# A change to a kernel

A Trainium2 kernel in Tile. Each change is traced through the code before it is run; then its result is given, and at the end why.

## The inputs

From the reference program:

~~~python
D_MODEL = 1024
BATCH = 1
SEQ = 256
DEPTH = 1
MOBA_HEADS = 8
MOBA_HEAD_DIM = 64
MOBA_WIDTH = MOBA_HEADS * MOBA_HEAD_DIM
MOBA_ROT_DIM = MOBA_HEAD_DIM // 4
MOBA_BLOCK = 256
MOBA_TOPK = 3
MOBA_Q_CHUNK = 128
MLA_HEADS = 8
MLA_NOPE = 64
MLA_ROPE = 32
MLA_V = 64
MLA_Q_LORA = 384
MLA_KV_LORA = 256
MLA_WIDTH = MLA_HEADS * MLA_V
MLA_Q_BLOCK = 128
ROPE_THETA = 500000.0
D_FF = 4 * D_MODEL
EPS = 1e-6
IN_WIDTH = 3 * MOBA_WIDTH + MLA_Q_LORA + MLA_KV_LORA + MLA_ROPE + 2 * D_MODEL
kernel_name = "hybrid_moba_mla_gated_block"
_drawn_inputs = setup_inputs
def setup_inputs(seed: int = 0) -> dict:
    key = jax.random.key(seed)
    ks = jax.random.split(key, 20)
    f32 = jnp.float32
    def w(k, shape, fan_in):
        return jax.random.normal(k, shape, f32) * (fan_in ** -0.5)
    def gain(k, n):
        return 1.0 + 0.1 * jax.random.normal(k, (DEPTH, n), f32)
    x = jax.random.normal(ks[0], (BATCH, SEQ, D_MODEL), f32)
    offsets = jax.random.randint(ks[1], (BATCH, 1), 0, 4096)
    positions = (offsets + jnp.arange(SEQ)[None, :]).astype(jnp.int32)
    return {
        "x": x,
        "positions": positions,
        "g_pre_mix": gain(ks[2], D_MODEL),
        "w_in": w(ks[3], (DEPTH, D_MODEL, IN_WIDTH), D_MODEL),
        "b_gate": 0.01 * jax.random.normal(ks[4], (DEPTH, 2 * D_MODEL), f32),
        "g_q_norm": gain(ks[5], MLA_Q_LORA),
        "w_uq": w(ks[6], (DEPTH, MLA_Q_LORA, MLA_HEADS * (MLA_NOPE + MLA_ROPE)), MLA_Q_LORA),
        "g_kv_norm": gain(ks[7], MLA_KV_LORA),
        "w_ukv": w(ks[8], (DEPTH, MLA_KV_LORA, MLA_HEADS * (MLA_NOPE + MLA_V)), MLA_KV_LORA),
        "w_branch_a": w(ks[9], (DEPTH, MOBA_WIDTH, D_MODEL), MOBA_WIDTH),
        "w_branch_b": w(ks[10], (DEPTH, MLA_WIDTH, D_MODEL), MLA_WIDTH),
        "w_out": w(ks[11], (DEPTH, D_MODEL, D_MODEL), D_MODEL),
        "g_post_mix": gain(ks[12], D_MODEL),
        "g_pre_mlp": gain(ks[13], D_MODEL),
        "w_up": w(ks[14], (DEPTH, D_MODEL, D_FF), D_MODEL),
        "w_down": w(ks[15], (DEPTH, D_FF, D_MODEL), D_FF),
        "g_post_mlp": gain(ks[16], D_MODEL),
    }
def setup_inputs(seed=0):
    import zlib
    import numpy as np
    out = dict(_drawn_inputs(seed))
    spreads = {}
    factors = {'b_gate': 8.0}
    for name, (base, spread) in spreads.items():
        noise = np.random.default_rng([zlib.crc32(name.encode()), seed]).standard_normal(out[name].shape)
        drawn = base * np.exp(spread * noise) if base else spread * noise
        out[name] = __import__('jax').numpy.asarray(drawn.astype(out[name].dtype))
    for name, factor in factors.items():
        out[name] = (out[name] * factor).astype(out[name].dtype)
    return out
~~~

## The kernel

This version passes the check below.

~~~python
import math
from contextlib import ExitStack
import numpy as np
import concourse.bass as bass
import concourse.tile as tile
from concourse import mybir
from concourse._compat import with_exitstack
F32 = mybir.dt.float32
F32R = mybir.dt.float32r
BF16 = mybir.dt.bfloat16
I32 = mybir.dt.int32
AF = mybir.ActivationFunctionType
OP = mybir.AluOpType
P = 128
D = 1024
S = 256
NT = S // P
KD = D // P
H = 8
DH = 64
QLORA, KVLORA, ROPE = 384, 256, 32
NOPE, DV = 64, 64
DQ = NOPE + ROPE
DFF = 4096
NF = DFF // P
EPS = 1e-6
C_Q, C_K, C_V, C_CQ, C_CKV, C_G = 0, 512, 1024, 1536, 1920, 2208
UNIT = 1024
PAIR = 2048
NEG = -1e30
WARM = 4
WARM_UP = 8
LAG = 2
QUOTA_A, QUOTA_B = 1900, 1900
ROW, SKEW = 512, 88
PLAIN = (0, 5, 10, 14, 15)
BEHIND = 3
THETA = 500000.0
INV_FREQ = [THETA ** (-(i * (2.0 / 32))) for i in range(16)]
TWO_PI = 2.0 * math.pi
PI_HI = 6.28125
PI_MID = 1.9340515136718750e-03
PI_LO = TWO_PI - PI_HI - PI_MID
MAGIC = 1.5 * 2.0 ** 23
PI_IN = 3.1415925
def _blocks():
    def a_blocks(key, w, n0, n1, nk, step):
        return [(f"{key}{k}", [(w, k, min(nk, k + step), n0, n1)]) for k in range(0, nk, step)]
    plan = []
    plan += [(f"q{k}", [("x_t", k, k + 1, 0, S)][:k] + [("w_in", k, k + 1, C_Q, C_K)]) for k in range(KD)]
    plan += a_blocks("cq", "w_in", C_CQ, C_CKV, KD, 2)
    plan += a_blocks("ckv", "w_in", C_CKV, C_G, KD, 3)
    for key, c in (("k", C_K), ("v", C_V)):
        plan += a_blocks(key, "w_in", c, c + 512, KD, 2)
    plan += a_blocks("uqr", "w_uqr", 0, H * ROPE, 3, 3)
    for i in range(2):
        plan += a_blocks(f"uq{i}_", "w_uqn", i * 256, (i + 1) * 256, 3, 3)
    plan += a_blocks("uk", "w_uk", 0, 512, 2, 2)
    plan += a_blocks("uv", "w_uv", 0, 512, 2, 2)
    for m in range(KD):
        for br in range(2):
            c = C_G + br * D + m * P
            plan.append((f"g{m}_{br}", [("w_in", 0, KD, c, c + P)]))
    for m in range(KD):
        c = (m * P, (m + 1) * P)
        plan.append((f"br{m}", [("w_branch_a", 0, 4, *c), ("w_branch_b", 0, 4, *c)]))
    plan += a_blocks("out", "w_out", 0, D, KD, 1)
    plan += a_blocks("upA", "w_up", 0, WARM * P, KD, PAIR // (WARM * P))
    for f in range(WARM, NF, 2):
        plan.append((f"up{f}", [("w_up", 0, KD, (f + j) * P, (f + j + 1) * P) for j in range(2)]))
    for f in range(0, NF, 2):
        plan.append((f"down{f}", [("w_down", f + j, f + j + 1, n * 512, (n + 1) * 512)
                                  for j in range(2) for n in (1, 0)]))
    return plan
def _block_table():
    table, off = {}, 0
    for key, parts in _blocks():
        width = sum((k1 - k0) * (n1 - n0) for _, k0, k1, n0, n1 in parts)
        table[key] = (off, width)
        off += P * width
    return table, off
def layout(inputs):
    a = {k: np.asarray(v) for k, v in inputs.items()}
    w = {k: a[k][0] for k in ("w_in", "w_branch_a", "w_branch_b", "w_out", "w_up", "w_down")}
    w["x_t"] = a["x"][0].T
    uq = a["w_uq"][0].reshape(QLORA, H, DQ)
    w["w_uqn"] = uq[:, :, :NOPE].reshape(QLORA, H * NOPE)
    w["w_uqr"] = uq[:, :, NOPE:].reshape(QLORA, H * ROPE)
    ukv = a["w_ukv"][0].reshape(KVLORA, H, NOPE + DV)
    w["w_uk"] = ukv[:, :, :NOPE].reshape(KVLORA, H * NOPE)
    w["w_uv"] = ukv[:, :, NOPE:].reshape(KVLORA, H * DV)
    blocks = []
    for _, parts in _blocks():
        cols = []
        for name, k0, k1, n0, n1 in parts:
            v = w[name][k0 * P:k1 * P, n0:n1].reshape(k1 - k0, P, n1 - n0)
            cols.append(v.transpose(1, 0, 2).reshape(P, -1))
        blocks.append(np.concatenate(cols, axis=1).reshape(-1))
    def columns(v):
        return v.reshape(-1, P).T
    return {
        "x": np.ascontiguousarray(a["x"][0]),
        "pos_col": np.ascontiguousarray(columns(a["positions"][0])),
        "xt": np.concatenate(
            [columns(a[k][0]) for k in ("g_pre_mix", "g_q_norm", "g_kv_norm", "g_pre_mlp", "b_gate")]
            + [a["x"][0].T[:P]], axis=1),
        "g_post": np.ascontiguousarray(np.concatenate([a["g_post_mix"], a["g_post_mlp"]], axis=0)),
        "weights": np.concatenate(blocks),
    }
@with_exitstack
def block_kernel(ctx: ExitStack, tc: tile.TileContext, x, xt, pos_col, g_post_in, weights, out):
    nc = tc.nc
    table, _ = _block_table()
    keep = ctx.enter_context(tc.tile_pool(name="keep", bufs=1))
    ctx.enter_context(tc.tile_pool(name="edge", bufs=1, side="right")).tile([P, 120], F32, name="edge")
    first_half, attention_part = ExitStack(), ExitStack()
    late, wts = (first_half.enter_context(tc.tile_pool(name=n, bufs=b, side="right"))
                 for n, b in (("late", 1), ("wts", 5)))
    att = attention_part.enter_context(tc.tile_pool(name="att", bufs=1))
    acc = ctx.enter_context(tc.tile_pool(name="acc", bufs=4, space=bass.MemoryType.PSUM))
    wk = ctx.enter_context(tc.tile_pool(name="wk", bufs=4, space=bass.MemoryType.PSUM))
    def acc_tile():
        return acc.tile([P, 512], F32, name="acc", tag="acc")
    def wk_tile():
        return wk.tile([P, 512], F32, name="wk", tag="wk")
    def after(later, earlier):
        tc.add_manual_dep(later.ins, earlier.ins.name,
                          mybir.DependencyInfo(mybir.DependencyClass.NoSync, mybir.DependencyReason.DATA),
                          reason="order")
    last_split = []
    def unit(key, skew=0):
        off, width = table[key]
        raw = wts.tile([P, UNIT], F32, name="raw", tag="raw", bufs=6)[:, :width]
        nc.sync.dma_start(raw, weights[off:off + P * width].rearrange("(p c) -> p c", c=width))
        return halves_of(raw, skew)
    def halves_of(raw, skew=0):
        hi, lo = (wts.tile([P, UNIT + ROW // 4], F32R, name=n, tag=n)[:, skew // 4:skew // 4 + raw.shape[-1]]
                  for n in ("whi", "wlo"))
        last_split[:] = nc.scalar.activation(hi, raw, AF.Copy), nc.vector.tensor_tensor(lo, raw, hi, op=OP.subtract)
        return hi, lo
    def mm3(ps, a_hi, a_lo, b_hi, b_lo, first, last, a_lo_last=False):
        nc.tensor.matmul(ps, a_hi, b_hi, start=first, stop=False)
        for i in range(2):
            a, b = (a_lo, b_hi) if a_lo_last == (i == 1) else (a_hi, b_lo)
            nc.tensor.matmul(ps, a, b, start=False, stop=last and i == 1)
    NCOL = 8 + 3 + 2 + 8 + 16
    front = keep.tile([P, NCOL + S], F32, name="front")
    cols = front[:, :NCOL]
    pos_i = keep.tile([P, NT], I32, name="pos_i")
    nc.gpsimd.dma_start(pos_i, pos_col)
    G_PRE, G_Q, G_KV, G_MLP, B_GATE = 0, 8, 11, 13, 21
    def col(base, i):
        return cols[:, base + i:base + i + 1]
    ones = keep.tile([P, P], F32, name="ones")
    nc.gpsimd.memset(ones, 1.0)
    ident = keep.tile([P, P], F32, name="ident")
    nc.gpsimd.affine_select(ident, ones, pattern=[[-1, P]], base=0, channel_multiplier=1,
                            compare_op=OP.is_equal, fill=0.0)
    inv_freq = att.tile([P, 16], F32, name="inv_freq")
    for i in range(16):
        nc.gpsimd.memset(inv_freq[:, i:i + 1], INV_FREQ[i])
    mask = att.tile([P, 2 * P], F32, name="mask")
    nc.gpsimd.memset(mask, 0.0)
    nc.gpsimd.affine_select(mask[:, P:], mask[:, P:], pattern=[[-1, P]], base=0, channel_multiplier=1,
                            compare_op=OP.is_ge, fill=NEG)
    stat = keep.tile([P, 176], F32, name="stat")
    used = [0]
    def stat_cols(n):
        used[0] += n
        return stat[:, used[0] - n:used[0]]
    def rsqrt(v, factor=None):
        w = v.shape[1]
        r, t = stat_cols(w), stat_cols(w)
        nc.vector.tensor_scalar(r.bitcast(I32), v.bitcast(I32), -0.5, float(0x5F3759DF), op0=OP.mult, op1=OP.add)
        for three in (3.0, 12.0, 768.0):
            for c in range(w):
                rc, tc_ = r[:, c:c + 1], t[:, c:c + 1]
                nc.vector.scalar_tensor_tensor(tc_, rc, v[:, c:c + 1], rc, op0=OP.mult, op1=OP.mult)
                nc.vector.scalar_tensor_tensor(rc, tc_, three, rc, op0=OP.subtract, op1=OP.mult)
        if factor is None:
            nc.vector.tensor_scalar(r, r, -1.0 / 8192, None, op0=OP.mult)
        else:
            nc.vector.scalar_tensor_tensor(r, r, -1.0 / 8192, factor, op0=OP.mult, op1=OP.mult)
        return r
    def mean_eps(ss, n):
        v = stat_cols(ss.shape[1])
        nc.vector.tensor_scalar(v, ss, 1.0 / n, EPS, op0=OP.mult, op1=OP.add)
        return v
    def sum_squares(src, scale, accum):
        sq = keep.tile([P, D], BF16, name="sq", tag="sq")
        return nc.scalar.activation(sq[:, :src.shape[-1]], src, AF.Square, scale=scale, accum_out=accum)
    xt_hi = keep.tile([P, KD, S], F32R, name="xt_hi", tag="xt_hi")
    xt_lo = keep.tile([P, KD, S], F32R, name="xt_lo", tag="xt_lo")
    def x_and_q(k):
        off, width = table[f"q{k}"]
        raw = wts.tile([P, UNIT], F32, name="raw", tag="raw", bufs=6)[:, :width]
        if k == 0:
            nc.sync.dma_start(front, xt)
        nc.sync.dma_start(raw, weights[off:off + P * width].rearrange("(p c) -> p c", c=width))
        x_raw, w_raw = (raw[:, :S], raw[:, S:]) if k else (front[:, NCOL:], raw)
        nc.scalar.activation(xt_hi[:, k], x_raw, AF.Copy, scale=col(G_PRE, k))
        nc.vector.scalar_tensor_tensor(xt_lo[:, k], x_raw, col(G_PRE, k), xt_hi[:, k], op0=OP.mult, op1=OP.subtract)
        return halves_of(w_raw)
    x_sb = keep.tile([P, NT, D], F32, name="x_sb")
    def a_chunk(ps, key, n, x_hi, x_lo, nk, starts, blocks=None):
        starts = list(starts) + [nk]
        for k0, k1 in zip(starts, starts[1:]):
            u = unit(f"{key}{k0}") if blocks is None else blocks(k0)
            hi, lo = (v.rearrange("p (k n) -> p k n", n=n) for v in u)
            for k in range(k0, k1):
                for t in range(NT):
                    tok = slice(t * P, (t + 1) * P)
                    mm3(ps[t], x_hi[:, k, tok], x_lo[:, k, tok], hi[:, k - k0], lo[:, k - k0],
                        k == 0, k == nk - 1)
                yield 6 * n / 2.4
    def b_tile(ps, u, x_hi, x_lo, nk, base=0):
        hi, lo = u
        for k in range(nk):
            c = slice((base + k) * P, (base + k + 1) * P)
            mm3(ps, hi[:, c], lo[:, c], x_hi[:, k], x_lo[:, k], k == 0, k == nk - 1, True)
            yield 3 * S / 2.4
    def run(gen):
        for _ in gen:
            pass
    def weave(steps, filler, quota):
        debt = 0.0
        for step in steps:
            step()
            debt += quota
            while debt > 0:
                cost = next(filler, None)
                if cost is None:
                    break
                debt -= cost
    ctx.enter_context(tc.manual_schedule(engines={nc.tensor.engine}))
    zeros = att.tile([P, 512], BF16, name="zeros", tag="rb")
    nc.vector.memset(zeros, 0.0)
    first = stat_cols(1)
    nc.scalar.activation(first, zeros[:, :1], AF.Copy)
    zp = wk_tile()
    for _ in range(WARM_UP):
        nc.tensor.matmul(zp, zeros[:, :P], zeros, start=True, stop=True)
    q_ps = [wk_tile() for _ in range(NT)]
    run(a_chunk(q_ps, "q", 512, xt_hi, xt_lo, KD, range(KD), x_and_q))
    cps = [[acc_tile()[:, :n] for _ in range(NT)] for n in (QLORA, KVLORA + ROPE)]
    run(a_chunk(cps[0], "cq", QLORA, xt_hi, xt_lo, KD, range(0, KD, 2)))
    ss_x = stat_cols(NT)
    for t in range(NT):
        nc.sync.dma_start(x_sb[:, t], x[t * P:(t + 1) * P, :])
        sum_squares(x_sb[:, t], 1.0, ss_x[:, t:t + 1])
    rstd = rsqrt(mean_eps(ss_x, D))
    ms1 = stat_cols(NT)
    nc.vector.tensor_scalar(ms1, ss_x, 1.0 / D, 1.0, op0=OP.mult, op1=OP.add)
    unit_of = rsqrt(ms1)
    nc.vector.tensor_scalar(unit_of.bitcast(I32), unit_of.bitcast(I32), 0x7F800000, None, op0=OP.bitwise_and)
    unit_half, unit_inv, unit_eps = (stat_cols(NT) for _ in range(3))
    nc.vector.tensor_scalar(unit_half, unit_of, -0.5, None, op0=OP.mult)
    nc.vector.reciprocal(unit_inv, unit_of)
    nc.vector.scalar_tensor_tensor(unit_eps, unit_of, EPS, unit_of, op0=OP.mult, op1=OP.mult)
    for t in range(NT):
        nc.scalar.activation(x_sb[:, t], x_sb[:, t], AF.Copy, scale=unit_of[:, t:t + 1])
    tables_behind = last_split[1]
    run(a_chunk(cps[1], "ckv", KVLORA + ROPE, xt_hi, xt_lo, KD, (0, 3, 6)))
    NC = QLORA + KVLORA
    cN = att.tile([P, NT, NC], F32, name="cN", tag="t6")
    kr = att.tile([P, NT, DQ], F32, name="kr")
    nc.gpsimd.memset(kr, 0.0)
    att.tile([P, 48], F32, name="pad_kr")
    ss_c = stat_cols(2 * NT)
    for i, n in enumerate((QLORA, KVLORA)):
        for t in range(NT):
            sum_squares(cps[i][t][:, :n], rstd[:, t:t + 1], ss_c[:, i * NT + t:i * NT + t + 1])
        both = rsqrt(mean_eps(ss_c[:, i * NT:(i + 1) * NT], n), rstd)
        for t in range(NT):
            nc.scalar.activation(cN[:, t, i * QLORA:i * QLORA + n], cps[i][t][:, :n], AF.Copy, scale=both[:, t:t + 1])
            if i:
                nc.vector.tensor_scalar(kr[:, t, NOPE:], cps[i][t][:, n:], rstd[:, t:t + 1], None, op0=OP.mult)
    def rope(v, c, s, shape):
        a = att.tile([P, 256], F32, name="ra", tag="ra")
        b = att.tile([P, 256], F32, name="rb", tag="rb")
        n = shape[1] * shape[2] * shape[3]
        pat = "p (h two r) -> p h two r"
        a = a[:, :n].rearrange(pat, two=2, r=shape[3])
        b = b[:, :n].rearrange(pat, two=2, r=shape[3])
        nc.vector.tensor_tensor(a, v, c.to_broadcast(shape), op=OP.mult)
        nc.vector.tensor_tensor(b, v, s.to_broadcast(shape), op=OP.mult)
        nc.vector.tensor_tensor(v[:, :, 0], a[:, :, 0], b[:, :, 1], op=OP.subtract)
        nc.vector.tensor_tensor(v[:, :, 1], a[:, :, 1], b[:, :, 0], op=OP.add)
    def transposes(ps, blocks, n=P):
        for i, b in enumerate(blocks):
            nc.tensor.transpose(ps[:n, i * P:(i + 1) * P], b, ident)
    qk = late.tile([P, NT, 2 * H, DH], F32, name="qk", tag="m0")
    kz = [att.tile([P, H, S], F32R, name=f"kz{i}", tag=("m1", "m4")[i]) for i in range(2)]
    qT = [pool.tile([P, H // 2, S], F32R, name=f"qT{i}", tag=tag) for i, (pool, tag) in enumerate(((att, "qT"), (keep, "gp1")))]
    vN = att.tile([P, NT, H, DH], F32, name="vN", tag="vN")
    for z in kz:
        nc.gpsimd.memset(z[:].bitcast(F32), 0.0)
    def flat(v):
        return v.rearrange("p a b -> p (a b)")
    def roped_heads(i, ps):
        for t in range(NT):
            v = qk[:, t, i * H:(i + 1) * H]
            nc.scalar.activation(flat(v), ps[t], AF.Copy, scale=rstd[:, t:t + 1])
            rope(v[:, :, 0:16].rearrange("p h (two r) -> p h two r", two=2),
                 cos[:, t, None, None, 0:16:2], sin[:, t, None, None, 0:16:2], [P, H, 2, 8])
    def head_transposes(i):
        for b0 in (0, 2):
            ps = wk_tile()
            transposes(ps, [flat(qk[:, t, i * H + 2 * b:i * H + 2 * b + 2]) for b in (b0, b0 + 1) for t in range(NT)])
            psv = ps.rearrange("p (b s) -> p b s", b=2)
            if i == 0:
                parts = [(slice(0, P), slice(b0, b0 + 2))]
            else:
                parts = [(slice(64 * j, 64 * j + 64), slice(2 * b0 + j, 2 * b0 + 4, 2)) for j in range(2)]
            hi, lo = (qT, kz)[i]
            for rows, heads in parts:
                nc.scalar.copy(hi[rows, heads], psv[rows])
                nc.vector.tensor_tensor(lo[rows, heads], psv[rows], hi[rows, heads], op=OP.subtract)
    pos = stat_cols(NT)
    after(nc.vector.tensor_copy(pos, pos_i), tables_behind)
    ang = att.tile([P, 2, NT, 16], F32, name="ang")
    kk = att.tile([P, 2, NT, 16], F32, name="kk")
    for j in range(2):
        for t in range(NT):
            nc.vector.tensor_scalar(ang[:, j, t], inv_freq, pos[:, t:t + 1], None, op0=OP.mult)
        nc.vector.tensor_scalar(kk[:, j], ang[:, j], 1.0 / TWO_PI, 0.25 * j, op0=OP.mult, op1=OP.add)
    nc.vector.tensor_scalar(kk, kk, MAGIC, None, op0=OP.add)
    nc.vector.tensor_scalar(kk, kk, -MAGIC, None, op0=OP.add)
    for c in (PI_HI, PI_MID, PI_LO):
        nc.vector.scalar_tensor_tensor(ang, kk, -c, ang, op0=OP.mult, op1=OP.add)
    nc.vector.tensor_scalar(ang[:, 1], ang[:, 1], math.pi / 2, None, op0=OP.add)
    nc.vector.tensor_scalar(ang, ang, PI_IN, -PI_IN, op0=OP.min, op1=OP.max)
    trig = att.tile([P, 2, NT, 16], F32, name="trig")
    nc.scalar.activation(trig, ang, AF.Sin)
    sin, cos = trig[:, 0], trig[:, 1]
    roped_heads(0, q_ps)
    ps = [wk_tile() for _ in range(NT)]
    run(a_chunk(ps, "k", 512, xt_hi, xt_lo, KD, range(0, KD, 2)))
    roped_heads(1, ps)
    head_transposes(0)
    vps = [acc_tile() for _ in range(NT)]
    v_chunk = a_chunk(vps, "v", 512, xt_hi, xt_lo, KD, range(0, KD, 2))
    ct_hi = late.tile([P, 5, S], F32R, name="ct_hi", tag="m6")
    ct_lo = late.tile([P, 5, S], F32R, name="ct_lo", tag="m7")
    for b0 in (0, 2, 4):
        next(v_chunk)
        cp = wk_tile()
        ks = range(b0, min(b0 + 2, 5))
        transposes(cp, [cN[:, t, k * P:(k + 1) * P] for k in ks for t in range(NT)])
        for k in ks:
            g = col(G_Q, k) if k < 3 else col(G_KV, k - 3)
            b = cp[:, (k - b0) * S:(k - b0 + 1) * S]
            nc.scalar.activation(ct_hi[:, k], b, AF.Copy, scale=g)
            nc.vector.scalar_tensor_tensor(ct_lo[:, k], b, g, ct_hi[:, k], op0=OP.mult, op1=OP.subtract)
    next(v_chunk)
    head_transposes(1)
    next(v_chunk)
    rb_ps = wk_tile()
    transposes(rb_ps, [rstd[:, t:t + 1].to_broadcast([P, P]) for t in range(NT)])
    rstd_row = att.tile([P, S], F32, name="rstd_row")
    nc.vector.tensor_copy(rstd_row, rb_ps[:, :S])
    next(v_chunk)
    att.tile([P, 64], F32, name="pad_o")
    o_hi = att.tile([P, 2, H // 2, S], F32R, name="o_hi", tag="m2")
    o_lo = att.tile([P, 2, H // 2, S], F32R, name="o_lo", tag="m3")
    last_exp = [None]
    def attention(br, products, v_of, scale):
        ranges = ((0, P), (P, 3 * P))
        probs, pts = {}, {}
        def softmax(h, sp):
            sm = att.tile([P, 3 * P], F32, name="sm", tag="sm", bufs=3)
            st = att.tile([P, 6], F32, name="st", tag="st", bufs=4)
            pr = att.tile([P, 3 * P], F32, name="pr", tag="pr", bufs=4)
            for t, (a, b) in enumerate(ranges):
                nc.vector.tensor_tensor_reduce(sm[:, a:b], sp[t], mask[:, 2 * P - (b - a):], scale=-scale, scalar=3.0e38,
                                               op0=OP.add, op1=OP.min, accum_out=st[:, t:t + 1])
                last_exp[0] = nc.scalar.activation(pr[:, a:b], sm[:, a:b], AF.Exp, bias=st[:, t:t + 1], scale=-1.0,
                                     accum_out=st[:, 2 + t:3 + t])
            nc.vector.reciprocal(st[:, 4:6], st[:, 2:4])
            for t, (a, b) in enumerate(ranges):
                nc.vector.tensor_scalar(pr[:, a:b], pr[:, a:b], st[:, 4 + t:5 + t], None, op0=OP.mult)
            probs[h] = pr
        def turned(h):
            pp = wk_tile()
            transposes(pp, [probs[h][:, c * P:(c + 1) * P] for c in range(3)])
            pts[h] = att.tile([P, 3 * P], F32, name="pt", tag="pt", bufs=3)
            nc.scalar.copy(pts[h], pp[:, :3 * P])
        def values(hp):
            op = wk_tile()
            for j in range(2):
                h = 2 * hp + j
                o = op[j * 64:(j + 1) * 64]
                nc.tensor.matmul(o[:, 0:S], v_of(0, h), pts[h][:, 0:S], start=True, stop=False)
                nc.tensor.matmul(o[:, P:S], v_of(1, h), pts[h][:, S:S + P], start=False, stop=True)
            nc.scalar.copy(o_hi[:, br, hp], op[:, :S])
            nc.vector.tensor_tensor(o_lo[:, br, hp], op[:, :S], o_hi[:, br, hp], op=OP.subtract)
        def step(i):
            if i < H:
                for h, sp in products(i).items():
                    softmax(h, sp)
            if 0 <= i - LAG < H:
                turned(i - LAG)
            j = i - LAG - 2
            if j >= 0 and j % 2 == 0:
                values(j // 2)
        return [lambda i=i: step(i) for i in range(H + LAG + 1)]
    def scores_a(h):
        if h % 2:
            return {}
        sp = [wk_tile()[:, :n].rearrange("p (h s) -> p h s", h=2) for n in (S, 2 * S)]
        for t in range(NT):
            q = [x[:, h // 2, t * P:(t + 1) * P] for x in qT]
            k = [x[:, h:h + 2, :(t + 1) * P] for x in kz]
            mm3(sp[t], *q, *k, True, True)
        return {h + j: [s[:, j] for s in sp] for j in range(2)}
    def scores_b(h):
        sp = wk_tile()
        q, k = qMT[:DQ, h], kMT[:DQ, h]
        nc.tensor.matmul(sp[:, 0:P], q[:, 0:P], k[:, 0:P], start=True, stop=True)
        nc.tensor.matmul(sp[:, P:3 * P], q[:, P:2 * P], k, start=True, stop=True)
        return {h: [sp[:, 0:P], sp[:, P:3 * P]]}
    qR = att.tile([P, NT, H, ROPE], F32, name="qR", tag="t6")
    vM = att.tile([P, NT, H, DV], F32, name="vM", tag="vM")
    qMT = late.tile([P, H, S], F32, name="qMT", tag="m0")
    kMT = late.tile([P, H, S], F32, name="kMT", tag="m5")
    gates = [att.tile([P, KD // 2, 2, S], F32, name=f"gates{i}", tag=("m4", "m1")[i]) for i in range(2)]
    def gate(m):
        return gates[m // 4][:, m % 4]
    gates_done = [0]
    def gate_tiles():
        for m in range(KD):
            ps = acc_tile()
            for br in range(2):
                yield from b_tile(ps[:, br * S:(br + 1) * S], unit(f"g{m}_{br}", SKEW), xt_hi, xt_lo, KD)
            nc.vector.tensor_tensor(gate(m), ps.rearrange("p (b s) -> p b s", b=2),
                                    rstd_row[:, None, :].to_broadcast([P, 2, S]), op=OP.mult)
            gates_done[0] += 1
    gate_work = gate_tiles()
    def some_gates(n):
        for _ in range(n * KD):
            yield next(gate_work)
    def latent_work():
        yield from v_chunk
        for t in range(NT):
            nc.scalar.activation(flat(vN[:, t]), vps[t], AF.Copy, scale=rstd[:, t:t + 1])
        for t in range(NT):
            rope(kr[:, t, None, NOPE:].rearrange("p h (two r) -> p h two r", two=2),
                 cos[:, t, None, None, :], sin[:, t, None, None, :], [P, 1, 2, 16])
        ps = [acc_tile()[:, :H * ROPE] for _ in range(NT)]
        yield from a_chunk(ps, "uqr", H * ROPE, ct_hi, ct_lo, 3, (0,))
        for t in range(NT):
            nc.scalar.copy(flat(qR[:, t]), ps[t])
            rope(qR[:, t].rearrange("p h (two r) -> p h two r", two=2),
                 cos[:, t, None, None, :], sin[:, t, None, None, :], [P, H, 2, 16])
        def nope(u, n, b, ks, dst):
            ps = acc_tile()
            for j in range(2):
                f = b * 2 + j
                for i, k in enumerate(ks):
                    c = slice(i * n + f * P, i * n + (f + 1) * P)
                    mm3(ps[:, j * S:(j + 1) * S], u[0][:, c], u[1][:, c], ct_hi[:, k], ct_lo[:, k],
                        i == 0, i == len(ks) - 1, True)
                    yield 3 * S / 2.4
            psv = ps.rearrange("p (b s) -> p b s", b=2)
            nc.scalar.copy(dst[:, 0:4:2], psv[0:64])
            nc.scalar.copy(dst[:, 1:4:2], psv[64:128])
        for i in range(2):
            yield from nope(unit(f"uq{i}_0", SKEW), 256, 0, range(3), qMT[0:NOPE, 4 * i:4 * i + 4])
        u = unit("uk0", SKEW)
        for i in range(2):
            yield from nope(u, 512, i, (3, 4), kMT[0:NOPE, 4 * i:4 * i + 4])
        ps = [acc_tile() for _ in range(NT)]
        yield from a_chunk(ps, "uv", 512, ct_hi[:, 3:5], ct_lo[:, 3:5], 2, (0,))
        for t in range(NT):
            nc.vector.tensor_copy(flat(vM[:, t]), ps[t])
        ps = wk_tile()
        transposes(ps, [kr[:, t] for t in range(NT)], DQ)
        nc.scalar.copy(kMT[NOPE:DQ, 0:4], ps[NOPE:DQ, None, :S].to_broadcast([ROPE, 4, S]))
        nc.vector.tensor_copy(kMT[NOPE:DQ, 4:8], ps[NOPE:DQ, None, :S].to_broadcast([ROPE, 4, S]))
        yield 218
        yield from some_gates(1)
        ps = wk_tile()
        transposes(ps, [flat(qR[:, t, h:h + 4]) for h in (0, 4) for t in range(NT)])
        psv = ps.rearrange("p (b s) -> p b s", b=2)
        for j in range(4):
            nc.scalar.copy(qMT[NOPE:DQ, j:H:4], psv[j * ROPE:(j + 1) * ROPE])
        yield 436
        yield from gate_work
    latent = latent_work()
    weave(attention(0, scores_a, lambda t, h: vN[:, t, h], DH ** -0.5), latent, QUOTA_A)
    weave(attention(1, scores_b, lambda t, h: vM[:, t, h], DQ ** -0.5), latent, QUOTA_B)
    g_post = []
    for i in range(2):
        g_post.append((late, keep)[i].tile([P, D], F32, name=f"g_post{i}", tag=f"gp{i}"))
        nc.sync.dma_start(g_post[i], bass.AP(tensor=g_post_in.tensor, offset=g_post_in.offset + i * D,
                                             ap=[[0, P], [1, D]]))
    mg_hi = late.tile([P, KD, S], F32R, name="mg_hi", tag="m0")
    mg_lo = late.tile([P, KD, S], F32R, name="mg_lo", tag="m5")
    def gates_up_to(m):
        while gates_done[0] < min(m, KD) and next(latent, None) is not None:
            pass
    gates_up_to(1)
    left = KD - gates_done[0]
    for m in range(KD):
        u = unit(f"br{m}", SKEW)
        ps = wk_tile()
        for br in range(2):
            run(b_tile(ps[:, br * S:(br + 1) * S], u, o_hi[:, br], o_lo[:, br], 4, base=4 * br))
            sig = nc.scalar.activation(gate(m)[:, br], gate(m)[:, br], AF.Sigmoid, bias=col(B_GATE, br * KD + m))
            after(sig, last_exp[0])
        pr = att.tile([P, 2 * S], F32, name="mp", tag="sm", bufs=3)
        nc.vector.tensor_tensor(pr, ps, gate(m).rearrange("p b s -> p (b s)"), op=OP.mult)
        sm = att.tile([P, S], F32, name="ms", tag=("ra", "rb")[m % 2])
        nc.vector.tensor_tensor(sm, pr[:, :S], pr[:, S:], op=OP.add)
        nc.scalar.copy(mg_hi[:, m], sm)
        nc.vector.tensor_tensor(mg_lo[:, m], sm, mg_hi[:, m], op=OP.subtract)
        gates_up_to(max(m + 2, KD - left + 1 + m))
    root = stat_cols(1)
    nc.vector.memset(root, 1.0)
    after(nc.scalar.activation(root, root, AF.Sqrt), sig)
    attention_part.close()
    mlp0 = ctx.enter_context(tc.tile_pool(name="mlp0", bufs=2, reuse_waits="tile"))
    mlp1 = []
    def mlp(tag):
        return mlp0 if tag in ("raw_u", "raw_d", "th", "tl", "m0n", "r") else mlp1[0]
    def split(src, tag, behind=(), parts=1, skew=0):
        n = src.shape[-1]
        size = {"b": 3 * 512, "u": PAIR + ROW // 4}.get(tag, PAIR)
        hi = mlp(f"{tag}h").tile([P, size], F32R, name=f"{tag}_hi", tag=f"{tag}h")[:, skew // 4:skew // 4 + n]
        lo = mlp(f"{tag}l").tile([P, size], F32R, name=f"{tag}_lo", tag=f"{tag}l")[:, skew // 4:skew // 4 + n]
        for i in range(parts):
            c = slice(i * n // parts, (i + 1) * n // parts)
            ops = nc.scalar.activation(hi[:, c], src[:, c], AF.Copy), \
                nc.vector.tensor_tensor(lo[:, c], src[:, c], hi[:, c], op=OP.subtract)
            if behind:
                for op, first in zip(ops, behind[i]):
                    after(op, first)
        return hi, lo
    def load(key, tag):
        off, width = table[key]
        raw = mlp0.tile([P, PAIR], F32, name=f"raw_{tag}", tag=f"raw_{tag}")[:, :width]
        nc.sync.dma_start(raw, weights[off:off + P * width].rearrange("(p c) -> p c", c=width))
        return raw
    def norm_of(yg, s, scale, g):
        root, v = stat_cols(1), []
        def add(y, c0, last=False):
            n = y.shape[-1]
            ss, v_next = stat_cols(1), stat_cols(1)
            sum_squares(y, scale, ss)
            nc.vector.scalar_tensor_tensor(yg[:, c0:c0 + n], y, s, g[:, c0:c0 + n], op0=OP.mult, op1=OP.mult)
            if last:
                nc.scalar.activation(root, ss, AF.Sqrt, scale=1.0 / D, bias=v[-1])
            if v:
                nc.vector.scalar_tensor_tensor(v_next, ss, 1.0 / D, v[-1], op0=OP.mult, op1=OP.add)
            else:
                nc.vector.tensor_scalar(v_next, ss, 1.0 / D, EPS, op0=OP.mult, op1=OP.add)
            v.append(v_next)
        def rest():
            r, u = stat_cols(1), stat_cols(1)
            nc.vector.reciprocal(r, root)
            nc.vector.scalar_tensor_tensor(u, r, v[-1], r, op0=OP.mult, op1=OP.mult)
            nc.vector.scalar_tensor_tensor(r, u, 3.0, r, op0=OP.subtract, op1=OP.mult)
            return r
        return add, rest
    x1_hi = keep.tile([P, KD, S], F32R, name="x1_hi", tag="xt_hi")
    x1_lo = keep.tile([P, KD, S], F32R, name="x1_lo", tag="xt_lo")
    turned = {}
    def half(t):
        return slice((1 - t) * P, (2 - t) * P)
    def turn(t, n):
        banks = [wk_tile() for _ in range(2)]
        blocks = [banks[j % 2][:, j // 2 * P:(j // 2 + 1) * P] for j in range(4)]
        for j, b in enumerate(blocks):
            nc.tensor.transpose(b, x_sb[:, t, (4 * n + j) * P:(4 * n + j + 1) * P], ident)
        for j, b in enumerate(blocks):
            k = 4 * n + j
            hi, lo = x1_hi[:, k, half(t)], x1_lo[:, k, half(t)]
            turned[t, n] = (nc.scalar.activation(hi, b, AF.Copy, scale=col(G_MLP, k)),
                            nc.vector.scalar_tensor_tensor(lo, b, col(G_MLP, k), hi, op0=OP.mult, op1=OP.subtract))
    up_a = []
    def mix():
        us = [unit(f"out{k}") for k in range(KD)]
        up_a[:] = [split(load(f"upA{k}", tag), "t") for k, tag in ((0, "u"), (4, "d"))]
        pieces = [[acc_tile() for n in range(2)] for t in range(NT)]
        def mms(t, n, k):
            c, tok = slice(n * 512, (n + 1) * 512), slice(t * P, (t + 1) * P)
            mm3(pieces[t][n], mg_hi[:, k, tok], mg_lo[:, k, tok], *(u[:, c] for u in us[k]), k == 0, k == KD - 1)
        for k in range(KD - 4):
            for t in range(NT):
                for n in range(2):
                    mms(t, n, k)
        for t in range(NT):
            yg = late.tile([P, D], F32, name="yg", tag=("m6", "m7")[t])
            add, rest = norm_of(yg, unit_half[:, t:t + 1], 1.0, g_post[0])
            for n in range(2):
                for k in range(KD - 4, KD):
                    if t == NT - 1 and n == 1 and k == KD - 1:
                        turn(0, 0)
                    mms(t, n, k)
                add(pieces[t][n], n * 512, n == 1)
            r = rest()
            for n in range(2):
                c = slice(n * 512, (n + 1) * 512)
                nc.vector.scalar_tensor_tensor(x_sb[:, t, c], yg[:, c], r, x_sb[:, t, c], op0=OP.mult, op1=OP.add)
    mix()
    first_half.close()
    mlp1.append(ctx.enter_context(tc.tile_pool(name="mlp1", bufs=2, side="right", reuse_waits="tile")))
    m0 = mlp0.tile([P, NT, WARM * P], F32, name="m0n", tag="m0n", bufs=1)
    turn(0, 1)
    for t in range(NT):
        ps = acc_tile()
        for k in range(KD):
            if t == 0 and k == KD - 1:
                turn(1, 0)
            hi, lo = up_a[k // 4]
            c = slice((k % 4) * 512, (k % 4 + 1) * 512)
            mm3(ps, x1_hi[:, k, half(t)], x1_lo[:, k, half(t)], hi[:, c], lo[:, c], k == 0, k == KD - 1)
        if t == 0:
            turn(1, 1)
        nc.scalar.activation(m0[:, t], ps, AF.Relu)
    ss2 = stat_cols(NT)
    for t in range(NT):
        after(sum_squares(x_sb[:, t], 1.0, ss2[:, t:t + 1]), turned[1, 1][0])
    inv_ms = stat_cols(NT)
    nc.vector.scalar_tensor_tensor(inv_ms, ss2, 1.0 / D, unit_eps, op0=OP.mult, op1=OP.add)
    nc.vector.reciprocal(inv_ms, inv_ms)
    ms_half = stat_cols(NT)
    nc.vector.tensor_scalar(ms_half, inv_ms, -0.5, None, op0=OP.mult)
    for t in range(NT):
        nc.scalar.activation(x_sb[:, t], x_sb[:, t], AF.Copy, scale=unit_inv[:, t:t + 1])
    forms = {}
    def square(i, src, relu):
        r = mlp("r").tile([P, 4, P], F32, name="r", tag="r")
        if relu:
            nc.scalar.activation(flat(r), src, AF.Relu)
        else:
            nc.scalar.copy(flat(r), src)
        m = mlp("m").tile([P, 8, P], F32, name="m", tag="m")
        nc.scalar.activation(m[:, :4], r, AF.Square)
        if i in PLAIN:
            nc.vector.tensor_tensor(m[:, 4:6], m[:, 1:4:2], m[:, 0:4:2], op=OP.subtract)
            used = slice(0, 6)
        else:
            stt, tt = nc.vector.scalar_tensor_tensor, nc.vector.tensor_tensor
            stt(m[:, 4], m[:, 0], -1.0, m[:, 2], op0=OP.mult, op1=OP.subtract)
            tt(m[:, 5], m[:, 1], m[:, 0], op=OP.subtract)
            stt(m[:, 6], m[:, 4], -1.0, m[:, 1], op0=OP.mult, op1=OP.subtract)
            tt(m[:, 7], m[:, 3], m[:, 6], op=OP.subtract)
            used = slice(1, 8)
        n = used.stop - used.start
        hi, lo = (mlp(f"m{s}").tile([P, 7, P], F32R, name=f"m_{s}", tag=f"m{s}", bufs=4)[:, :n] for s in ("hi", "lo"))
        nc.scalar.activation(hi, m[:, used], AF.Copy)
        nc.vector.tensor_tensor(lo, m[:, used], hi, op=OP.subtract)
        forms[i] = hi, lo, used.start
    n_pairs = NF // 2
    banks, last_pair = {}, {q: n_pairs - 1 for q in (3, 4, 5)}
    opened = set()
    def bank(q):
        if q not in banks:
            banks[q] = acc_tile() if 2 <= q <= 5 else wk_tile()
        return banks[q]
    def product(q, i, a, b, w, out=None, last=None):
        ps = bank(q) if out is None else out
        first = q not in opened
        opened.add(q)
        stop = i == last_pair.get(q, max(j for j in range(n_pairs) if j not in PLAIN))
        *m, a0 = forms[i]
        mm3(ps, *(x[:, a - a0] for x in m), *(x[:, b] for x in w), first, stop if last is None else last)
    def block(n):
        return slice(n * 512, (n + 1) * 512)
    def columns(i, behind):
        last_two = i >= n_pairs - 2
        raw = load(f"down{2 * i}", "u" if last_two else "d")
        if i in PLAIN:
            return [split(raw, "u" if last_two else "t", behind)]
        b = raw.rearrange("p (n c) -> p n c", c=512)
        t = mlp("tt").tile([P, 4, 512], F32, name="t", tag="tt", bufs=1)
        tt = nc.vector.tensor_tensor
        op = tt(t[:, 0:2], b[:, 1:3], b[:, 0:1].to_broadcast([P, 2, 512]), op=OP.subtract)
        if behind:
            after(op, behind[0][1])
        tt(t[:, 2], b[:, 2], t[:, 0], op=OP.add)
        tt(t[:, 3], b[:, 3], t[:, 2], op=OP.subtract)
        return [split(raw[:, 512:], "b", behind), split(flat(t), "t", behind)]
    def down(i, behind=()):
        w = columns(i, behind)
        if i in PLAIN:
            for q, a, b in ((5, 0, 0), (5, 2, 2), (4, 0, 1), (4, 2, 3), (2, 1, 1), (2, 3, 3), (3, 4, 0), (3, 5, 2)):
                product(q, i, a, block(b), w[0])
        else:
            for q, a, b in ((1, 1, 0), (3, 7, 1), (2, 3, 2)):
                product(q, i, a, block(b), w[0])
            for q, a, b in ((5, 4, 0), (7, 5, 1), (6, 6, 2), (4, 2, 3)):
                product(q, i, a, block(b), w[1])
    for i in range(WARM // 2, n_pairs):
        ps = wk_tile()
        behind = {2: (turned[0, 1], turned[1, 0]), 3: (turned[1, 1],)}.get(i, ())
        w = split(load(f"up{2 * i}", "u"), "u", behind, max(len(behind), 1), SKEW)
        for j in range(2):
            run(b_tile(ps[:, j * S:(j + 1) * S], w, x1_hi, x1_lo, KD, base=j * KD))
            if i == WARM // 2 and j == 0:
                for f0 in range(0, WARM, 2):
                    m0_ps = wk_tile()
                    transposes(m0_ps, [m0[:, t, k * P:(k + 1) * P] for k in (f0, f0 + 1) for t in (1, 0)])
                    square(f0 // 2, m0_ps, False)
        square(i, ps, True)
        if i >= BEHIND:
            down(i - BEHIND, (turned[1, 1],) if i <= BEHIND + 1 else ())
    down(n_pairs - BEHIND, ())
    fin = mlp("tt").tile([P, 4, 512], F32, name="fin", tag="tt", bufs=1)
    total, y = (mlp("raw_d").tile([P, NT, D], F32, name=n, tag="raw_d") for n in ("total", "y"))
    w = [columns(i, ())[0] for i in (n_pairs - 2, n_pairs - 1)]
    pairs = tuple(zip((n_pairs - 2, n_pairs - 1), w))
    tt = nc.vector.tensor_tensor
    nc.scalar.copy(fin[:, 0], bank(1))
    tt(fin[:, 1], bank(6), fin[:, 0], op=OP.add)
    tt(fin[:, 2], bank(7), fin[:, 1], op=OP.add)
    tt(fin[:, 3], bank(2), fin[:, 0], op=OP.add)
    norms = [norm_of(y[:, t], ms_half[:, t:t + 1], inv_ms[:, t:t + 1], g_post[1]) for t in range(NT)]
    def both(q, blocks, out=None, c=slice(0, 512)):
        n = 0
        for i, wi in pairs:
            for a, b in blocks:
                n += 1
                cols_ = slice(b * 512 + c.start, b * 512 + c.stop)
                product(q, i, a, cols_, wi, out, n == 4)
    def finish(t):
        r = norms[t][1]()
        for i in range(2):
            c = slice(i * 512, (i + 1) * 512)
            nc.vector.scalar_tensor_tensor(y[:, t, c], y[:, t, c], r, x_sb[:, t, c], op0=OP.mult, op1=OP.add)
            (nc.sync, nc.scalar)[i].dma_start(out[t * P:(t + 1) * P, c], y[:, t, c])
    both(5, ((0, 0), (2, 2)))
    tt(total[:, 1, 512:], bank(5), fin[:, 2], op=OP.add)
    norms[1][0](total[:, 1, 512:], 512)
    tt(fin[:, 1], bank(5), fin[:, 1], op=OP.add)
    both(4, ((0, 1), (2, 3)))
    tt(total[:, 1, :512], bank(4), fin[:, 2], op=OP.add)
    norms[1][0](total[:, 1, :512], 0, True)
    both(3, ((4, 0), (5, 2)))
    finish(1)
    tt(total[:, 0, 512:], bank(3), fin[:, 1], op=OP.add)
    norms[0][0](total[:, 0, 512:], 512)
    for n in range(2):
        c = slice(n * 256, (n + 1) * 256)
        ps = wk_tile()[:, :256]
        both(f"last{n}", ((1, 1), (3, 3)), ps, c)
        tt(total[:, 0, c], ps, fin[:, 3, c], op=OP.add)
        norms[0][0](total[:, 0, c], n * 256, n == 1)
    finish(0)
_ARGS = ["x", "xt", "pos_col", "g_post", "weights"]
def kernel(**inputs):
    import concourse.bacc as bacc
    from concourse.bass_utils import run_bass_kernel_spmd
    nc = bacc.Bacc("TRN2", target_bir_lowering=False, num_devices=1)
    laid = layout(inputs)
    arrays, args = {}, []
    for name in _ARGS:
        a = laid[name]
        arrays[f"in_{name}"] = a
        args.append(nc.dram_tensor(f"in_{name}", a.shape, mybir.dt.from_np(a.dtype), kind="ExternalInput").ap())
    o = nc.dram_tensor("out_0", (S, D), F32, kind="ExternalOutput").ap()
    with tile.TileContext(nc) as tc:
        block_kernel(tc, *args, o)
    r = run_bass_kernel_spmd(nc, [arrays], core_ids=[0])
    return r.results[0]["out_0"].reshape(1, S, D)
~~~

## The check

Each version is built for the chip and then run in the instruction-level simulator with its race detector on. The run must end, and the outputs must be finite and agree with the reference within bounds. A version can fail by a data race, a semaphore race, a deadlock, NaN or inf, wrong values, a read of memory that it has not written, or a refusal by the build. The simulator fills memory that was never written with NaN and refuses most reads of bytes that still belong to an earlier tile. Tile gives a tile its slot at its first write; tiles of one tag take their slots in the order in which the code first writes them, while other ready work may be reordered; a deadlock over slots is found when the kernel is built.

## Change 1, to the kernel above

~~~diff
--- before.py
+++ after.py
@@ -33,7 +33,7 @@
 LAG = 2
 QUOTA_A, QUOTA_B = 1900, 1900
 ROW, SKEW = 512, 88
-PLAIN = (0, 5, 10, 14, 15)
+PLAIN = (0, 14, 15)
 BEHIND = 3
 THETA = 500000.0
 INV_FREQ = [THETA ** (-(i * (2.0 / 32))) for i in range(16)]
@@ -536,10 +536,12 @@
                 for op, first in zip(ops, behind[i]):
                     after(op, first)
         return hi, lo
-    def load(key, tag):
+    def source(key):
         off, width = table[key]
-        raw = mlp0.tile([P, PAIR], F32, name=f"raw_{tag}", tag=f"raw_{tag}")[:, :width]
-        nc.sync.dma_start(raw, weights[off:off + P * width].rearrange("(p c) -> p c", c=width))
+        return weights[off:off + P * width].rearrange("(p c) -> p c", c=width)
+    def load(key):
+        raw = mlp0.tile([P, PAIR], F32, name="raw_u", tag="raw_u")
+        nc.sync.dma_start(raw, source(key))
         return raw
     def norm_of(yg, s, scale, g):
         root, v = stat_cols(1), []
@@ -580,7 +582,7 @@
     up_a = []
     def mix():
         us = [unit(f"out{k}") for k in range(KD)]
-        up_a[:] = [split(load(f"upA{k}", tag), "t") for k, tag in ((0, "u"), (4, "d"))]
+        up_a[:] = [split(load(f"upA{k}"), "t") for k in (0, 4)]
         pieces = [[acc_tile() for n in range(2)] for t in range(NT)]
         def mms(t, n, k):
             c, tok = slice(n * 512, (n + 1) * 512), slice(t * P, (t + 1) * P)
@@ -641,11 +643,11 @@
             nc.vector.tensor_tensor(m[:, 4:6], m[:, 1:4:2], m[:, 0:4:2], op=OP.subtract)
             used = slice(0, 6)
         else:
-            stt, tt = nc.vector.scalar_tensor_tensor, nc.vector.tensor_tensor
-            stt(m[:, 4], m[:, 0], -1.0, m[:, 2], op0=OP.mult, op1=OP.subtract)
+            tt = nc.vector.tensor_tensor
+            tt(m[:, 4], m[:, 0], m[:, 2], op=OP.subtract)
             tt(m[:, 5], m[:, 1], m[:, 0], op=OP.subtract)
-            stt(m[:, 6], m[:, 4], -1.0, m[:, 1], op0=OP.mult, op1=OP.subtract)
-            tt(m[:, 7], m[:, 3], m[:, 6], op=OP.subtract)
+            tt(m[:, 6], m[:, 4], m[:, 1], op=OP.subtract)
+            tt(m[:, 7], m[:, 3], m[:, 6], op=OP.add)
             used = slice(1, 8)
         n = used.stop - used.start
         hi, lo = (mlp(f"m{s}").tile([P, 7, P], F32R, name=f"m_{s}", tag=f"m{s}", bufs=4)[:, :n] for s in ("hi", "lo"))
@@ -668,20 +670,39 @@
         mm3(ps, *(x[:, a - a0] for x in m), *(x[:, b] for x in w), first, stop if last is None else last)
     def block(n):
         return slice(n * 512, (n + 1) * 512)
+    def halves(tag, n):
+        return [mlp(f"{tag}{c}").tile([P, n], F32R, name=f"{tag}_{x}", tag=f"{tag}{c}") for c, x in (("h", "hi"), ("l", "lo"))]
+    def split_into(hi, lo, src, behind):
+        ops = nc.scalar.activation(hi, src, AF.Copy), nc.vector.tensor_tensor(lo, src, hi, op=OP.subtract)
+        for op, first in zip(ops, behind[0] if behind else ()):
+            after(op, first)
     def columns(i, behind):
-        last_two = i >= n_pairs - 2
-        raw = load(f"down{2 * i}", "u" if last_two else "d")
+        key = f"down{2 * i}"
+        if i >= n_pairs - 2:
+            return [split(load(key), "u")]
+        src = source(key)
+        raw = mlp0.tile([P, 3 * 512], F32, name="raw_d", tag="raw_d")
+        sums = [mlp("tt").tile([P, 2, 512], F32, name=f"t{n}", tag=("ta", "tb")[n], bufs=2 - n) for n in range(2 - (i in PLAIN))]
+        nc.sync.dma_start(raw, src[:, 512:])
+        hi, lo = halves("t", PAIR)
         if i in PLAIN:
-            return [split(raw, "u" if last_two else "t", behind)]
-        b = raw.rearrange("p (n c) -> p n c", c=512)
-        t = mlp("tt").tile([P, 4, 512], F32, name="t", tag="tt", bufs=1)
+            nc.sync.dma_start(sums[0][:, 0], src[:, :512])
+            split_into(hi[:, :512], lo[:, :512], sums[0][:, 0], behind)
+            split_into(hi[:, 512:], lo[:, 512:], raw, behind)
+            return [(hi, lo)]
+        b = [src[:, n * 512:(n + 1) * 512].rearrange("p (n c) -> p n c", n=1) for n in range(4)]
+        nc.sync.dma_start(sums[0], src[:, 512:3 * 512].rearrange("p (n c) -> p n c", n=2))
+        nc.gpsimd.dma_start(sums[0], b[0].to_broadcast([P, 2, 512]), accum_op=OP.add)
         tt = nc.vector.tensor_tensor
-        op = tt(t[:, 0:2], b[:, 1:3], b[:, 0:1].to_broadcast([P, 2, 512]), op=OP.subtract)
+        op = tt(sums[1][:, 0], raw[:, 512:1024], sums[0][:, 0], op=OP.add)
         if behind:
             after(op, behind[0][1])
-        tt(t[:, 2], b[:, 2], t[:, 0], op=OP.add)
-        tt(t[:, 3], b[:, 3], t[:, 2], op=OP.subtract)
-        return [split(raw[:, 512:], "b", behind), split(flat(t), "t", behind)]
+        tt(sums[1][:, 1], raw[:, 1024:], sums[1][:, 0], op=OP.add)
+        blocks = split(raw, "b", behind)
+        for n in range(2):
+            c = slice(n * 1024, (n + 1) * 1024)
+            split_into(hi[:, c], lo[:, c], flat(sums[n]), behind)
+        return [blocks, (hi, lo)]
     def down(i, behind=()):
         w = columns(i, behind)
         if i in PLAIN:
@@ -695,7 +716,7 @@
     for i in range(WARM // 2, n_pairs):
         ps = wk_tile()
         behind = {2: (turned[0, 1], turned[1, 0]), 3: (turned[1, 1],)}.get(i, ())
-        w = split(load(f"up{2 * i}", "u"), "u", behind, max(len(behind), 1), SKEW)
+        w = split(load(f"up{2 * i}"), "u", behind, max(len(behind), 1), SKEW)
         for j in range(2):
             run(b_tile(ps[:, j * S:(j + 1) * S], w, x1_hi, x1_lo, KD, base=j * KD))
             if i == WARM // 2 and j == 0:
@@ -707,15 +728,15 @@
         if i >= BEHIND:
             down(i - BEHIND, (turned[1, 1],) if i <= BEHIND + 1 else ())
     down(n_pairs - BEHIND, ())
-    fin = mlp("tt").tile([P, 4, 512], F32, name="fin", tag="tt", bufs=1)
-    total, y = (mlp("raw_d").tile([P, NT, D], F32, name=n, tag="raw_d") for n in ("total", "y"))
+    fin = [mlp("tt").tile([P, 2, 512], F32, name=f"fin{n}", tag="ta", bufs=2)[:, j] for n in range(2) for j in range(2)]
+    total, y = (mlp(tag).tile([P, NT, D], F32, name=n, tag=tag) for n, tag in (("total", "th"), ("y", "tl")))
     w = [columns(i, ())[0] for i in (n_pairs - 2, n_pairs - 1)]
     pairs = tuple(zip((n_pairs - 2, n_pairs - 1), w))
     tt = nc.vector.tensor_tensor
-    nc.scalar.copy(fin[:, 0], bank(1))
-    tt(fin[:, 1], bank(6), fin[:, 0], op=OP.add)
-    tt(fin[:, 2], bank(7), fin[:, 1], op=OP.add)
-    tt(fin[:, 3], bank(2), fin[:, 0], op=OP.add)
+    nc.scalar.copy(fin[0], bank(1))
+    tt(fin[1], bank(6), fin[0], op=OP.add)
+    tt(fin[2], bank(7), fin[1], op=OP.add)
+    tt(fin[3], bank(2), fin[0], op=OP.add)
     norms = [norm_of(y[:, t], ms_half[:, t:t + 1], inv_ms[:, t:t + 1], g_post[1]) for t in range(NT)]
     def both(q, blocks, out=None, c=slice(0, 512)):
         n = 0
@@ -731,21 +752,21 @@
             nc.vector.scalar_tensor_tensor(y[:, t, c], y[:, t, c], r, x_sb[:, t, c], op0=OP.mult, op1=OP.add)
             (nc.sync, nc.scalar)[i].dma_start(out[t * P:(t + 1) * P, c], y[:, t, c])
     both(5, ((0, 0), (2, 2)))
-    tt(total[:, 1, 512:], bank(5), fin[:, 2], op=OP.add)
+    tt(total[:, 1, 512:], bank(5), fin[2], op=OP.subtract)
     norms[1][0](total[:, 1, 512:], 512)
-    tt(fin[:, 1], bank(5), fin[:, 1], op=OP.add)
+    tt(fin[1], bank(5), fin[1], op=OP.subtract)
     both(4, ((0, 1), (2, 3)))
-    tt(total[:, 1, :512], bank(4), fin[:, 2], op=OP.add)
+    tt(total[:, 1, :512], bank(4), fin[2], op=OP.add)
     norms[1][0](total[:, 1, :512], 0, True)
     both(3, ((4, 0), (5, 2)))
     finish(1)
-    tt(total[:, 0, 512:], bank(3), fin[:, 1], op=OP.add)
+    tt(total[:, 0, 512:], bank(3), fin[1], op=OP.add)
     norms[0][0](total[:, 0, 512:], 512)
     for n in range(2):
         c = slice(n * 256, (n + 1) * 256)
         ps = wk_tile()[:, :256]
         both(f"last{n}", ((1, 1), (3, 3)), ps, c)
-        tt(total[:, 0, c], ps, fin[:, 3, c], op=OP.add)
+        tt(total[:, 0, c], ps, fin[3][:, c], op=OP.add)
         norms[0][0](total[:, 0, c], n * 256, n == 1)
     finish(0)
 _ARGS = ["x", "xt", "pos_col", "g_post", "weights"]
~~~

### Trace

1. The hunks, in order.
 - `PLAIN` becomes `(0, 14, 15)`, so pairs 5 and 10 take the seven-product form.
 - `load` splits into `source` (a DRAM view) and `load`, always tag `raw_u`, [P, 2048].
 - `mix` puts both `upA` loads on `raw_u`.
 - `square` changes the signs of m4, m6 and m7.
 - `halves`, `split_into` and a new `columns`: `raw_d` is [P, 1536], tags `ta` (bufs 2) and `tb` (bufs 1) replace `tt`, and a gpsimd accumulating DMA is added.
 - The `up` split calls `load` without a tag.
 - `fin` becomes a list of views of `ta` tiles; `total` and `y` move to tags `th` and `tl`.
 - The final combinations use `fin[k]`, and two adds become subtracts.

2. Does the algebra still hold with the new signs? In a `down` block, b0=(f0,n1), b1=(f0,n0), b2=(f1,n1), b3=(f1,n0). In `m`, m0=(f0,t1), m1=(f0,t0), m2=(f1,t1), m3=(f1,t0). New sums: t0=b1+b0, t1=b2+b0, t2=b2+t0, t3=b3+t2. New forms: m4=m0-m2, m5=m1-m0, m6=m0-m2-m1, m7=m3+m6.
 - `bank(5) - fin[2]` is m4·t0 - m5·t1 - m6·t2 - m1·b1. The b0 coefficient is m0-m2-m1+m0-m0+m2+m1 = m0. For b1 it is 0, for b2 it is m2. Correct for (t1,n1).
 - `bank(3) + (bank(5) - fin[1])` is m7·b2 + m4·t0 - m6·t2 - m1·b1: b0 gives m1, b1 gives 0, b2 gives m3. Correct for (t0,n1).
 - `bank(4) + fin[2]` is m2·t3 + m5·t1 + m6·t2 + m1·b1: b0 gives 0, b1 gives m0, b2 gives 0, b3 gives m2. Correct.
 - `bank(2) + fin[0]` is m3·b3 + m1·b1, correct.
 The plain pairs put m0·b0+m2·b2 in bank 5 with a plus sign and the difference in bank 3, which fits the plus signs on bank 5 and bank 3. Values close.

3. Accumulation flags. `stop` for banks 1, 2, 6, 7 is at max(j not in PLAIN) = 13, run by `down(n_pairs - BEHIND, ())`, that is `down(13)`. Banks 3, 4, 5 stop through `n == 4` in `both`. `down(0)` still opens 5, 4, 2, 3, and `down(1)` still opens 1, 7, 6. Nothing moved.

4. Widths. `load` drops `[:, :width]`. `upA` is 4·512 = 2048, `up` is 2·8·128 = 2048, `down` is 4·512 = 2048. All equal `PAIR`.

5. Is the accumulating DMA legal and ordered? `nc.gpsimd.dma_start(sums[0], b[0].to_broadcast([P, 2, 512]), accum_op=OP.add)` has fp32 on both sides and is issued from GpSimd. The Trainium skill's DMA page ties accumulate to SWDGE, lets a source repeat and wants each destination element named once; here each of the 2·512 elements is named once. The same page warns that an accumulate beside another access of its bytes can lose a write and must wait for the earlier DMA's semaphore. The earlier writer is `nc.sync.dma_start(sums[0], ...)` into the same tile, so a write-after-write dependency is tracked and a wait is generated. The readers, `tt(sums[1][:, 0], ...)` and `split_into`, follow through the same tile. Closed.

6. Are `columns` reads initialised? Nonplain: `raw` = `src[:, 512:]` holds b1, b2, b3. `raw[:, 512:1024]` is b2 and `raw[:, 1024:]` is b3, as step 2 used. `split(raw, "b", behind)` gives w[0] indices 0, 1, 2 = b1, b2, b3. `hi[:, 0:1024]` comes from `sums[0]` and `hi[:, 1024:2048]` from `sums[1]`, giving t0..t3. Plain pair 0: only `sums[0][:, 0]` is written and only that is read; `hi[:, 512:]` is 1536 wide against `raw` 1536. Indexes `block(0..3)` are all covered. Closed.

7. Space. `raw_d` falls from 2·8192 to 2·6144 bytes, which is -4096. `ta` is 2·4096 and `tb` 4096, 12288 in place of `tt` at 8192, which is +4096. `total` and `y` are 2·1024·4 = 8192 bytes, equal to a `th` or `tl` slot. Net zero.

8. Slots in the steady loop. `sums[0]` rotates over two `ta` slots. For `down(1)`: DMA, accumulate, the two adds into `tb`, then two splits; nothing holding `ta` needs a later `ta`. The single `tb` is released by its splits. `th`/`tl`: pair i needs the slot of pair i-2, whose matmuls stand earlier on the PE. No cycle.

9. Now the tail's list:
 `fin = [mlp("tt").tile([P, 2, 512], F32, name=f"fin{n}", tag="ta", bufs=2)[:, j] for n in range(2) for j in range(2)]`.
 How many tiles does this make? The `.tile(...)` call lies in the element expression, evaluated for (n,j) = (0,0), (0,1), (1,0), (1,1). That is four separate tiles T0..T3 of tag `ta`, each 4096 bytes with only one half used, not two tiles with two views each. Tag `ta` has two slots.

10. First writes in code order:
 - `nc.scalar.copy(fin[0], bank(1))`: T0 takes a slot once an earlier `sums[0]` is released.
 - `tt(fin[1], bank(6), fin[0], op=OP.add)`: T1 takes the other slot.
 - `tt(fin[2], bank(7), fin[1], op=OP.add)`: T2 needs a slot and must wait for T0 or T1 to be released.
 - `tt(fin[3], bank(2), fin[0], op=OP.add)`: T3 needs a slot after T2.

11. Can T0 be released before T2 is written? T0's accessors are the copy, the `fin[1]` add and the `fin[3]` add. The last one is T3's first write; it needs a `ta` slot itself, and first writes within a tag go in code order, T2 ahead of T3. Even taken first, it would need a slot while T0 and T1 hold both. So T0 stays held.

12. Can T1 be released first, by reordering? Its accessors include the `fin[2]` add, which reads it and is exactly the blocked instruction. A release waits on all accessors. The overwrite `tt(fin[1], bank(5), fin[1], op=OP.subtract)` is also behind that read as a write-after-read. So T1 waits on T2's first write, and T2's first write waits on T0 or T1. No reordering of other work helps, because the blocked instruction itself is an accessor of T1 and T3's write is an accessor of T0.

13. Remaining places: `fin[3][:, c]` has shape [P, 256] and would be fine; `total`/`y` take `th`/`tl` slots released by matmuls of pairs 12 and 13; `columns(14)` and `columns(15)` use `raw_u` and `uh`/`ul` only. None removes the cycle.

14. Weighing. The signs, the accumulating DMA and the space sum all close. One fault is certain on every schedule: four `ta` tiles live at once over two slots, with T2's slot depending on instructions that follow or include T2's and T3's first writes. The forecast is a slot deadlock at the `fin[2]` add, found when the kernel is built, before any value is computed.

Verdict before the run: it deadlocks (chance of passing: 3 in 100).

### Result

The version deadlocked.

~~~text
DeadlockException: Deadlock detected!
Tile fin1_3942 (needed by I-3960, InstTensorTensor from kernel.py::738) is waiting for a slot of tag 'ta' of pool 'mlp1' (bufs=2); all of that tag's slots are held by fin0_3940, fin0_3941.
If the tiles on a line above must be live at the same time, raise bufs= for their tag or give some of them another tag.
  line 784, in kernel: with tile.TileContext(nc) as tc:
~~~

## Trying a fix

Steps 9 to 12 found this fault. The refused `fin1_3942` is their T2, first written by the add that fills `fin[2]`; the holders `fin0_3940` and `fin0_3941` are T0 and T1, both live in tag `ta` with `bufs=2`. The repair tried here supplies four views of two tiles.

~~~diff
--- before.py
+++ after.py
@@ -729,5 +729,6 @@
             down(i - BEHIND, (turned[1, 1],) if i <= BEHIND + 1 else ())
     down(n_pairs - BEHIND, ())
-    fin = [mlp("tt").tile([P, 2, 512], F32, name=f"fin{n}", tag="ta", bufs=2)[:, j] for n in range(2) for j in range(2)]
+    fin_tiles = [mlp("tt").tile([P, 2, 512], F32, name=f"fin{n}", tag="ta", bufs=2) for n in range(2)]
+    fin = [f[:, j] for f in fin_tiles for j in range(2)]
     total, y = (mlp(tag).tile([P, NT, D], F32, name=n, tag=tag) for n, tag in (("total", "th"), ("y", "tl")))
     w = [columns(i, ())[0] for i in (n_pairs - 2, n_pairs - 1)]
~~~

Two tiles now take the two `ta` slots, freed by the splits of pairs 12 and 13, and no later `ta` tile is requested. Each tile has 2·512 floats, so the four views fit without overlap and the space total is unchanged. `total` and `y` need only `th` and `tl` slots whose matmuls stand earlier. What remains is a fault hidden behind the deadlock, chiefly around the accumulating DMA; the recounted signs and its tracked dependencies make that unlikely. Chance of passing: 87 in 100.

The patched version passed the check.

The pass confirms that two tiles of tag `ta` serve all four views and that nothing behind the deadlock fails the check, though the patched version was not run on a chip. The patch cures the fault and gives up no part of the change. The new signs, the accumulating DMA and the tag moves passed only together, so no hunk is proven alone. The code shows no second place to mend.

## Why change 1 failed

The rule that decides the case is Tile's: each `.tile(...)` call makes a new tile, and the tiles of one tag that are live together cannot exceed its `bufs`. The message states the slot side of it; the count of calls comes from the comprehension. Before the change, a single call made `fin` as one [P, 4, 512] tile of tag `tt`, so its four blocks shared one slot however they were read.

On a chip. The build stops while the instructions are being ordered, so no program exists and nothing reaches a chip.

The trace in hindsight. Steps 9 to 12 decided it, and they hold.

Step 8's "No cycle" for the loop's `ta`, `tb`, `th` and `tl` slots was argued briefly. The patched version keeps that code and passes, which supports it, as it does the sign algebra of step 2 and, in the simulator, the accumulating DMA of step 5.

To carry over. When a tile's views are built in a comprehension or a loop, count how often the `.tile(...)` call itself is evaluated, and compare the number of tiles live together with `bufs` of their tag.
